# A change to a kernel

A Trainium2 kernel in raw Bass. Each change is traced through the code before it is run; then its result is given, and at the end why.

## The inputs

From the reference program:

~~~python
D_MODEL = 1024
BATCH = 1
SEQ = 256
DEPTH = 2
GRID_W = 64
CTX_LEN = 256
ROPE_THETA = 10000.0
NORM_EPS = 1e-6
SUBLN_EPS = 1e-5
LN_EPS = 1e-5
Q_BLOCK = 128
A_GROUPS = 8
A_WIDTH = D_MODEL // 2
A_GROUP_DIM = A_WIDTH // A_GROUPS
A_CHUNK = 128
B_HEADS = 4
B_HEAD_DIM = 64
B_V_DIM = 2 * B_HEAD_DIM
B_WIDTH = B_HEADS * B_V_DIM
B_QK = B_HEADS * 2 * B_HEAD_DIM
EVEN_IN = 3 * A_WIDTH + 2 * B_QK + 2 * B_WIDTH
EVEN_MIX = A_WIDTH + B_WIDTH
EVEN_SPLITS = (A_WIDTH, 2 * A_WIDTH, 3 * A_WIDTH, 3 * A_WIDTH + B_QK,
               3 * A_WIDTH + 2 * B_QK, 3 * A_WIDTH + 2 * B_QK + B_WIDTH)
C_HEADS = 8
C_NOPE = 128
C_ROPE = 64
C_V = 128
C_Q_RANK = 256
C_KV_RANK = 128
C_WIDTH = C_HEADS * C_V
ODD_IN = C_Q_RANK + C_KV_RANK + C_ROPE + C_WIDTH
ODD_SPLITS = (C_Q_RANK, C_Q_RANK + C_KV_RANK, C_Q_RANK + C_KV_RANK + C_ROPE)
N_EVEN = (DEPTH + 1) // 2
N_ODD = DEPTH // 2
F32 = jnp.float32
GLA_HEADS = 4
GLA_VW = D_MODEL // 2
GLA_DV = GLA_VW // GLA_HEADS
GLA_LORA = 16
def setup_inputs(seed=0):
    out = dict(first_inputs(seed))
    for name, value in second_inputs(seed + 1).items():
        if name != "x":
            out[name + "_2"] = value
    return out
def setup_inputs(seed=0):
    import zlib
    import numpy as np
    out = dict(_drawn_inputs(seed))
    spreads = {}
    factors = {'norm_w': 4.775,
     'ada_b': 3.534,
     'a_bs': 7.172,
     'a_ln_w': 7.886,
     'a_ln_b': 8.0,
     'b_lq1': 4.838,
     'b_lk1': 2.781,
     'b_lq2': 200.0,
     'b_lk2': 4.395,
     'b_subln_w': 6.906,
     'c_q_norm_w': 8.0,
     'c_kv_norm_w': 8.0,
     'gla_a_b_2': 4.827,
     'gla_norm_g_2': 4.761,
     'rwkv_w2_2': 8.0,
     'rwkv_a0_2': 3.099,
     'rwkv_k_k_2': 3.323,
     'rwkv_lnx_g_2': 2.803,
     'rwkv_lnx_b_2': 4.949}
    for name, (base, spread) in spreads.items():
        noise = np.random.default_rng([zlib.crc32(name.encode()), seed]).standard_normal(out[name].shape)
        drawn = base * np.exp(spread * noise) if base else spread * noise
        out[name] = __import__('jax').numpy.asarray(drawn.astype(out[name].dtype))
    for name, factor in factors.items():
        out[name] = (out[name] * factor).astype(out[name].dtype)
    return out
~~~

## The kernel

This version passes the check below. Parts that the changes do not touch are left out, as marked.

~~~python
import math
from contextlib import ExitStack, contextmanager
import numpy as np
import concourse.bass as bass
from concourse import mybir
F32 = mybir.dt.float32
F32R = mybir.dt.float32r
BF16 = mybir.dt.bfloat16
U32 = mybir.dt.uint32
ALU = mybir.AluOpType
ACT = mybir.ActivationFunctionType
AX_X = mybir.AxisListType.X
P = 128
D = 1024
KC = D // P
T = 256
TC = 512
SLOT = 2048
SLOTS = 4
WB = SLOT // KC
# ... lines 21 to 23 left out
BANKS = 8
A_W, A_G = 512, 8
B_H, B_D, B_V = 4, 64, 128
C_H, C_N, C_R, C_V, C_Q, C_KV = 8, 128, 64, 128, 256, 128
G_H, G_K, G_V, G_LORA, G_TAU = 4, 64, 128, 16, 16.0
R_H, R_N = 8, 64
CH = 64
# ... lines 31 to 36 left out
def axial_tables():
    t = np.arange(T)
    half = B_D // 2
# ... lines 40 to 49 left out
def constants():
    i = np.arange(P)
    tiles = lambda a: np.concatenate([a[:P], a[P:]], -1)
# ... lines 53 to 62 left out
    parts["axcos"], parts["axsin"] = tiles(ca), tiles(sa)
# ... lines 64 to 108 left out
NROWS = _o
class Steps:
    def __init__(self, sem):
        self.sem, self.n = sem, 0
    def step(self, ins):
        ins.then_inc(self.sem, 1)
        self.n += 1
        return self.n
    def settle(self, eng, n=None):
        eng.wait_ge(self.sem, self.n if n is None else n)
def spread(ap, axis, n):
    a = ap.unsqueeze(axis)
    shape = list(a.shape)
    shape[axis] = n
    return a.broadcast_to(shape)
class Core:
    def __init__(self, nc, ctx, dram):
# ... lines 126 to 130 left out
        self.bank = [ctx.enter_context(nc.psum_tensor(f"bank{b}", [P, BANK], F32)) for b in range(BANKS)]
        self.landed = [self.sem(f"weights_landed{s}") for s in range(SLOTS)]
        self.filled = self.sem("bank_filled")
        self.drained = {"act": self.sem("act_drained"), "dve": self.sem("dve_drained")}
# ... lines 135 to 140 left out
        self.ndrained = {"act": 0, "dve": 0}
# ... lines 142 to 150 left out
    def sb(self, name, shape, dt=F32):
        self.made[name] = self.made.get(name, 0) + 1
        if self.made[name] > 1:
            name = f"{name}_{self.made[name]}"
        return self.ctx.enter_context(self.nc.sbuf_tensor(name, shape, dt))
    @contextmanager
    def room(self):
        outer = self.ctx
        with ExitStack() as self.ctx:
            yield
        self.ctx = outer
    def sem(self, name):
        return self.whole.enter_context(self.nc.semaphore(name))
    def col(self, name, i=0, n=1):
        o = COL_AT[name][0] + i
        return self.cols[:, o:o + n] if o < COLS2 else self.cols1[:, o - COLS2:o - COLS2 + n]
    def feed(self, sync, count):
# ... lines 168 to 178 left out
    def ask_root(self, dve, x, scale, eps):
        dve.tensor_scalar(x, x, scale, eps, ALU.mult, ALU.add).then_inc(self.radicand, 1)
        self.asked += 1
        dve.wait_ge(self.rooted, self.asked)
        self.dve.step(dve.reciprocal(x, x))
        self.dve.settle(dve)
    def root(self, act, x):
        self.answered += 1
        act.wait_ge(self.radicand, self.answered)
        act.activation(x, x, ACT.Sqrt).then_inc(self.rooted, 1)
    def begin(self):
        self.taken_before = self.taken
# ... lines 191 to 197 left out
class Fills:
    def __init__(self, k, owners):
        self.k, self.owners = k, owners
        self.base = k.nfilled
        self.dbase = dict(k.ndrained)
# ... lines 203 to 207 left out
        k.ndrained.update(seen)
    def bank(self, n):
        return self.k.bank[n % BANKS]
    def wait_free(self, pe, n):
        if n >= BANKS:
            owner, count = self.count[n - BANKS]
            pe.wait_ge(self.k.drained[owner], count)
    def wait_drained(self, eng, n):
        owner, count = self.count[n]
        eng.wait_ge(self.k.drained[owner], count)
    def fill(self, ins):
        ins.then_inc(self.k.filled, 1)
# ... lines 220 to 222 left out
    def drain(self, n, ins):
        ins.then_inc(self.k.drained[self.owners[n]], 1)
class Split:
    def __init__(self, k, widths, ahead=False):
        self.k, self.widths = k, widths
# ... lines 228 to 249 left out
    def low(self, eng, h):
# ... lines 251 to 255 left out
        eng.tensor_tensor(k.lo[g % PARTS][:, 0:n], src, k.hi[g % PARTS][:, 0:n].bitcast(F32), ALU.subtract).then_inc(k.lo_ready, 1)
    def parts(self, pe, h):
        k, g, w = self.k, self.h0 + h, self.widths[h // PARTS]
# ... lines 259 to 263 left out
        mm.then_inc(self.k.consumed, 1)
    def wait_done(self, eng, h):
        eng.wait_ge(self.k.consumed, self.h0 + h + 1)
class Ahead:
    def __init__(self, k):
        self.split = Split(k, [k.plan[k.taken][1] // KC], ahead=True)
        k.split_ahead = PARTS
    def high(self, act):
        for h in range(PARTS):
            self.split.high(act, h)
# ... lines 274 to 280 stand in the diff
    with nc.Block() as block:
        k.begin()
        split = Split(k, widths)
        counts, seen = [], dict(k.ndrained)
        for b in range(n):
# ... lines 286 to 293 stand in the diff
                norm.tensor(pe)
            for b in range(n):
                if b >= 2:
                    for name in ("act", "dve"):
                        pe.wait_ge(k.drained[name], counts[b - 2][name])
                for part in range(PARTS):
                    w = split.parts(pe, PARTS * b + part)
                    if norm and b == 0:
                        norm.wait_chunk(pe, KC // PARTS * (part + 1) - 1)
                    for i, (kind, arg) in enumerate(outs(b)):
                        bank = k.bank[4 * (b % 2) + i]
                        groups = [(0, widths[b])] if kind == "token" else arg
                        for j, (f0, f1) in enumerate(groups):
                            for c in range(KC // PARTS):
                                cc = KC // PARTS * part + c
                                for q, (wp, xp) in enumerate(((0, 0), (0, 1), (1, 0))):
                                    if kind == "token":
                                        out, lhs, rhs = bank[:, 0:f1], x[xp][:, cc, arg * P:arg * P + P], w[wp][:, c, :]
                                    else:
                                        out, lhs, rhs = bank[0:f1 - f0, j * tokens:(j + 1) * tokens], w[wp][:, c, f0:f1], x[xp][:, cc, 0:tokens]
# ... lines 314 to 319 stand in the diff
                norm.squares(eng)
            for b in range(-1, n):
                for h in range(PARTS * (b + 1), PARTS * (b + 2)):
                    if h < PARTS * n and act:
                        split.high(eng, h)
                    if h < PARTS * n and low:
                        split.low(eng, h)
                if norm and b == -1 and name != "pool":
                    (norm.scalar if act else norm.vector)(eng)
                if b >= 0 and name != "pool":
                    for i in range(len(outs(b))):
# ... lines 331 to 336 stand in the diff
        @block.vector
        def _(dve):
            program("dve", dve)
        @block.gpsimd
        def _(pool):
            program("pool", pool)
        @block.sync
        def _(sync):
            for dst, src in loads:
                sync.dma_start(dst, src).then_inc(loaded, 16)
            k.feed(sync, n)
            if loads:
                sync.wait_ge(loaded, 16 * len(loads))
def copy(kind, eng, dst, src, func=ACT.Copy):
# ... lines 351 to 353 left out
def plan_columns(k, w, c0, c1):
    for c in range(c0, c1, WB):
        n = min(WB, c1 - c)
        k.plan.append((w.rearrange("(k p) n -> p k n", p=P)[:, :, c:c + n], KC * n))
def setup(k):
    nc, d = k.nc, k.d
    k.h = k.sb("residual", [P, KC, TC])
    k.ones = k.sb("ones", [P, P])
    k.cols1 = k.sb("cols1", [P, NCOLS - COLS2])
    loaded = k.sem("setup_loaded")
    with nc.Block() as block:
        k.begin()
        @block.sync
        def _(sync):
            sync.dma_start(k.cols[:, :], d["cols"][:, 0:COLS2]).then_inc(loaded, 16)
            sync.dma_start(k.cols1[:, :], d["cols"][:, COLS2:NCOLS]).then_inc(loaded, 16)
            k.feed(sync, 0)
        @block.scalar
        def _(act):
            o = CONST_AT["ident"][0]
            act.dma_start(k.ident[:, :], d["const"][:, o:o + P]).then_inc(loaded, 16)
            o = CONST_AT["ones"][0]
            act.dma_start(k.ones[:, :], d["const"][:, o:o + P]).then_inc(loaded, 16)
            act.dma_start(k.h[:, :, 0:T], d["xT"].rearrange("(k p) t -> p k t", p=P)).then_inc(loaded, 16)
            act.dma_start(k.h[:, :, T:TC], d["ctxT"].rearrange("(k p) t -> p k t", p=P)).then_inc(loaded, 16)
            act.wait_ge(loaded, 96)
def modulation(k):
# ... lines 381 to 383 left out
    with k.room():
# ... lines 385 to 387 left out
        ready, turned = k.sem("cond_ready"), k.sem("mod_turned")
        with nc.Block() as block:
# ... lines 390 to 392 left out
            def _(act):
                k.act.step(act.activation(cond[:, :, :].rearrange("p k c -> p (k c)"), k.col("cond", 0, 16), ACT.Silu))
                k.act.settle(act)
                act.activation(parts[:, :, 0:2], cond[:, :, :], ACT.Copy).then_inc(ready, 1)
                for h in range(PARTS * n):
                    split.high(act, h)
            @block.tensor
            def _(pe):
                pe.wait_ge(ready, 2)
                for b in range(n):
                    if b >= BANKS:
                        pe.wait_ge(k.drained["dve"], k.ndrained["dve"] + b - BANKS + 1)
                    for part in range(PARTS):
                        hi, lo = split.parts(pe, PARTS * b + part)
                        for c in range(KC // PARTS):
                            cc = KC // PARTS * part + c
                            pe.matmul(k.bank[b % BANKS][0:4, 0:WB], parts[:, cc, :], hi[:, c, :], start=(cc == 0), stop=False,
                                      skip_group_check=True)
# ... lines 411 to 413 left out
                for layer in range(2):
                    pe.wait_ge(k.drained["dve"], k.ndrained["dve"] + 12 * (layer + 1))
# ... lines 416 to 420 left out
            def _(dve):
                S = k.dve
                dve.wait_ge(ready, 1)
                dve.tensor_tensor(parts[:, :, 2:4], cond[:, :, :], parts[:, :, 0:2].bitcast(F32), ALU.subtract).then_inc(ready, 1)
                for b in range(n + 1):
# ... lines 426 to 428 left out
                    if b >= 1:
                        split.wait_done(dve, PARTS * b - 1)
                        dve.tensor_copy(rowed[:, b - 1, :], k.bank[(b - 1) % BANKS][0:4, 0:WB]).then_inc(k.drained["dve"], 1)
# ... lines 432 to 443 left out
            def _(sync):
                k.feed(sync, n)
        k.ndrained["dve"] += n
class RmsNorm:
    def __init__(self, k, layer, tokens, out, work):
        self.k, self.layer, self.tokens, self.out, self.work = k, layer, tokens, out, work
        self.squared, self.summed, self.scaled, self.rounded, self.ready = (
            k.sem(f"{s}_{layer}") for s in ("squared", "summed", "scaled", "rounded", "normed"))
        self.rstd = k.sb("rms_rstd", [P, tokens])
# ... lines 453 to 455 left out
    def tensor(self, pe):
        k = self.k
        for c in range(KC):
            pe.wait_ge(self.squared, c + 1)
            mm = pe.matmul(k.bank[7][:, 0:self.tokens], k.ones[:, :], self.work[:, c, 0:self.tokens], start=(c == 0), stop=(c == KC - 1))
        mm.then_inc(self.summed, 1)
    def scalar(self, act):
        k = self.k
        k.root(act, self.rstd[:, :])
        for c in range(KC):
# ... lines 466 to 475 left out
            act.activation(self.out[0][:, c, 0:self.tokens], x, ACT.Copy).then_inc(self.rounded, 1)
    def vector(self, dve):
# ... lines 478 to 483 left out
        for c in range(KC + 2):
            if c < KC:
                dve.tensor_tensor(self.work[:, c, 0:n], k.h[:, c, 0:n], self.rstd[:, :], ALU.mult).then_inc(self.scaled, 1)
            if c >= 2:
                dve.wait_ge(self.rounded, c - 1)
                dve.tensor_tensor(lo[:, c - 2, 0:n], self.work[:, c - 2, 0:n], hi[:, c - 2, 0:n].bitcast(F32), ALU.subtract).then_inc(self.ready, 1)
    def wait_chunk(self, pe, c):
        pe.wait_ge(self.ready, c + 1)
# ... lines 492 to 496 left out
        def _(pe):
            norm.tensor(pe)
        @block.gpsimd
        def _(pool):
            ahead.low(pool)
        @block.scalar
        def _(act):
            norm.squares(act)
            ahead.high(act)
            norm.scalar(act)
        @block.vector
        def _(dve):
            norm.vector(dve)
        @block.sync
        def _(sync):
            k.feed(sync, 0)
def project_out(k, src, tokens, update, name):
    per = 2 if tokens == T else 1
    outs = [("feature", [(0, P), (P, 2 * P)])] if per == 2 else [("feature", [(0, P)]), ("feature", [(P, 2 * P)])]
    project(k, src, tokens, [WB] * (D // WB), lambda b: outs,
            lambda kind, eng, b, i, bank: update(eng, 2 * b + i, bank), lambda b, i: "dve")
def to_feature_major(k, jobs, name, project_next=False):
# ... lines 519 to 521 left out
    with nc.Block() as block:
# ... lines 523 to 530 left out
        def _(pe):
            for n, (sources, _) in enumerate(jobs):
                fills.wait_free(pe, n)
                for j, s in enumerate(sources):
                    w = s.shape[1]
                    mm = pe.transpose(fills.bank(n)[0:w, j * P:j * P + P], s, k.ident[:, :])
                fills.fill(mm)
# ... lines 538 to 548 left out
        def _(dve):
            for n in range(0 if pairs else 1, len(jobs), 1 if pairs else 2):
                fills.wait_full(dve, n)
                if pairs:
                    dve.wait_ge(highs, n + 1)
                    fills.drain(n, dve.tensor_tensor(jobs[n][1][1], views(n), jobs[n][1][0].bitcast(F32), ALU.subtract))
# ... lines 555 to 557 left out
        def _(pool):
            if ahead:
                ahead.low(pool)
        @block.sync
        def _(sync):
            k.feed(sync, 0)
def rope_axial(eng, k, x, cos, sin, heads, tmp, S=None):
    S = S or k.pool
    xv = x.rearrange("p (h s e d) -> p (h s) e d", h=heads, s=2, e=2)
    tv = tmp.rearrange("p (h s e d) -> p (h s) e d", h=heads, s=2, e=2)
    x4 = x.rearrange("p (h s e d) -> p h s e d", h=heads, s=2, e=2)
    t4 = tmp.rearrange("p (h s e d) -> p h s e d", h=heads, s=2, e=2)
    s4 = sin.rearrange("p (s e d) -> p s e d", s=2, e=2)
    for s in range(2):
        for e in range(2):
            S.step(eng.tensor_tensor(t4[:, :, s, e, :], x4[:, :, s, 1 - e, :], spread(s4[:, s, e, :], 1, heads), ALU.mult))
    S.settle(eng)
    x3, t3 = x.rearrange("p (h d) -> p h d", h=heads), tmp.rearrange("p (h d) -> p h d", h=heads)
# ... lines 576 to 673 stand in the diff
    n_units = len(units)
    prob = k.sb("prob", [P, 3, 2, TC])
    pT = k.sb("pT", [P, 2, TC])
    mx = k.sb("mx", [P, 3, 2])
    sums = k.sb("sums", [P, 3, 2])
    ss = k.sb("ss", [P, len(units)])
    junk = k.sb("junk", [P, B_V])
    scored, maxed, exped = k.sem("scored"), k.sem("maxed"), k.sem("exped")
    combined, turned, turned_out = k.sem("combined"), k.sem("turned"), k.sem("turned_out")
    mixed, squared, finished = k.sem("attended"), k.sem("out_squared"), k.sem("finished")
    keys = lambda m: (0, TC) if m < 2 else (T, TC)
    with nc.Block() as block:
        k.begin()
        @block.tensor
        def _(pe):
# ... lines 689 to 706 left out
            def attend(u):
# ... lines 708 to 716 left out
                mm.then_inc(mixed, 1)
# ... lines 718 to 725 left out
        def _(act):
            for u in range(n_units + 4):
# ... lines 728 to 736 left out
                if 2 <= u <= n_units + 1:
# ... lines 738 to 740 left out
                    if w >= 2:
                        act.wait_ge(mixed, w - 1)
                    act.activation(pT[:, w % 2, 0:b - a], k.bank[4 * (w % 2) + 2][:, 0:b - a], ACT.Copy).then_inc(turned_out, 1)
                if u >= 4:
                    w = u - 4
                    act.wait_ge(mixed, w + 1)
# ... lines 747 to 754 left out
        def _(dve):
            S = k.dve
            def maxes(u):
# ... lines 758 to 764 left out
                dve.tensor_scalar(mx[:, u % 3, :], mx[:, u % 3, :], -(B_D ** -0.5), None, ALU.mult).then_inc(maxed, 1)
            def combine(u):
# ... lines 767 to 774 left out
                dve.scalar_tensor_tensor(out=p0, in0=p1, scalar=s[:, 1:2], in1=p0, op0=ALU.mult, op1=ALU.add).then_inc(combined, 1)
            def finish(u):
# ... lines 777 to 779 left out
                dve.tensor_tensor(out, k.bank[4 * (u % 2) + 3][:, 0:B_V], row("subln_w"), ALU.mult).then_inc(finished, 1)
# ... lines 781 to 796 left out
        def _(sync):
            k.feed(sync, 0)
def attention(k, units, n_keys, scores_of, value_of, scale, bias_of, store, name):
# ... lines 800 to 807 left out
    normed, turned, turned_out = k.sem(f"normed_{name}"), k.sem(f"turned_{name}"), k.sem(f"turned_out_{name}")
    mixed, stored = k.sem(f"attended_{name}"), k.sem(f"stored_{name}")
# ... lines 810 to 884 left out
        def _(pool):
            ahead.low(pool)
        @block.sync
        def _(sync):
            k.feed(sync, 0)
def odd_project(k, xn, cq, ckv, zT, norm):
    def outs(b):
# ... lines 892 to 894 left out
    def store(name, eng, b, i, bank):
# ... lines 896 to 900 left out
def latent_norms(k, cq, ckv, row, const):
    nc = k.nc
    tmp = k.sb("odd_tmp", [P, C_Q])
# ... lines 904 to 932 left out
        def _(act):
            k.root(act, ss[:, 0:2])
            k.root(act, ss[:, 2:6])
        @block.sync
        def _(sync):
            k.feed(sync, 0)
def odd_queries(k, cqT, ckvT, qnT, qr, knT, v):
    nc = k.nc
    with nc.Block() as block:
# ... lines 942 to 947 left out
        def piece(n):
# ... lines 949 to 957 left out
            m, half = divmod(i, 2)
            return v[:, m, 512 * half:512 * half + 512], bank[:, :]
        @block.tensor
        def _(pe):
            for n, (kind, g, i) in enumerate(jobs):
# ... lines 963 to 981 left out
                else:
                    m, half = divmod(i, 2)
# ... lines 984 to 988 left out
        def _(act):
            for n in range(0, len(jobs), 2):
                dst, src = piece(n)
                fills.wait_full(act, n)
                fills.drain(n, act.activation(dst, src, ACT.Copy))
        @block.vector
        def _(dve):
            for n in range(1, len(jobs), 2):
                dst, src = piece(n)
                fills.wait_full(dve, n)
                fills.drain(n, dve.tensor_copy(dst, src))
        @block.sync
        def _(sync):
            k.feed(sync, 3)
def rotate_queries(k, qr, const):
    nc = k.nc
    tmp = k.sb("qrope_tmp", [P, 2, C_H * C_R])
    with nc.Block() as block:
# ... lines 1007 to 1011 left out
        def _(pool):
            rotate(pool, k.pool, 0)
        @block.vector
        def _(dve):
            rotate(dve, k.dve, 1)
        @block.sync
        def _(sync):
            k.feed(sync, 0)
def load(k, name, pairs):
    nc = k.nc
    loaded = k.sem(f"loaded_{name}")
    with nc.Block() as block:
        k.begin()
        @block.sync
        def _(sync):
            k.feed(sync, 0)
        @block.scalar
        def _(act):
            for dst, src in pairs:
                act.dma_start(dst, src).then_inc(loaded, 16)
            act.wait_ge(loaded, 16 * len(pairs))
def first_block(k):
    nc, d = k.nc, k.d
    h = k.h
    def residual(layer):
        def update(dve, n, bank):
            for s in range(2):
                c, o, which = (n, h[:, n, s * T:s * T + T], s) if layer == 0 else (n + s, h[:, n + s, 0:T], 0)
                ins = dve.scalar_tensor_tensor(out=o, in0=bank[:, s * T:s * T + T], scalar=k.mod[:, layer, 16 + c, which:which + 1],
                                               in1=o, op0=ALU.mult, op1=ALU.add)
                if s == 0:
                    k.dve.step(ins)
            return ins
        return update
    with k.room():
        rows = k.sb("rows", [P, NROWS])
        consts = k.sb("consts", [P, 2 * 128])
        wsT = k.sb("wsT", [P, A_G, P])
# ... lines 1050 to 1057 stand in the diff
            mix = k.sb("mix", [P, 4, D])
            with k.room():
                proj = k.sb("proj", [P, 4, 7 * A_W])
# ... lines 1061 to 1069 stand in the diff
                for c0, dst in ((3 * A_W, qT), (4 * A_W, kT)):
                    for m in range(4):
                        jobs.append(([proj[:, m, c0 + P * f:c0 + P * f + P] for f in range(4)], dst[:, :, m * P:m * P + P]))
                to_feature_major(k, jobs, "even_qk")
                with k.room():
                    diff_attention(k, proj, qT, kT, row, nlam[:, :], mix)
            mixT = k.sb("mixT_hi", [P, KC, TC], F32R), k.sb("mixT_lo", [P, KC, TC], F32R)
            jobs = [([mix[:, m, 512 * g + P * f:512 * g + P * f + P] for f in range(4)],
                     tuple(x[:, 4 * g:4 * g + 4, m * P:m * P + P] for x in mixT)) for g in range(2) for m in range(4)]
            to_feature_major(k, jobs, "even_mix", True)
            project_out(k, mixT, TC, residual(0), "even")
        with k.room():
# ... lines 1082 to 1084 left out
            with k.room():
                xn = k.sb("xn1_hi", [P, KC, TC], F32R), k.sb("xn1_lo", [P, KC, TC], F32R)
                odd_project(k, xn, cq, ckv, zT, RmsNorm(k, 1, TC, xn, k.sb("square1", [P, KC, TC])))
            with k.room():
                latent_norms(k, cq, ckv, row, const)
            cqT = k.sb("cqT", [P, 2, T])
            ckvT = k.sb("ckvT", [P, 2, TC])
# ... lines 1092 to 1097 left out
            knT = k.sb("knT", [P, C_H, TC])
# ... lines 1099 to 1110 left out
            def store(dve, unit, bank):
                m, hd = unit
                t = slice(m * P, m * P + P)
                gated = zT[:, hd, t]
# ... lines 1115 to 1126 left out
class LayerNorm:
    def __init__(self, k, g, b, name, work):
        self.k, self.g, self.b = k, g, b
        self.y = k.y
        self.work, self.mean, self.rstd = work[:, 0:KC, :], work[:, KC, :], work[:, KC + 1, :]
        self.summed, self.centred, self.squared, self.scaled, self.rounded, self.ready = (
            k.sem(f"{s}_{name}") for s in ("ln_summed", "ln_centred", "ln_squared", "ln_scaled", "ln_rounded", "ln_ready"))
# ... lines 1134 to 1142 left out
    def squares(self, act):
        for c in range(KC):
            act.wait_ge(self.centred, c + 1)
            act.activation(self.work[:, c, :], self.y[:, c, :], ACT.Square).then_inc(self.squared, 1)
# ... lines 1147 to 1155 left out
    def final(self, act):
        k = self.k
        k.root(act, self.rstd)
        for c in range(KC):
            act.wait_ge(self.scaled, c + 1)
            x = self.work[:, c, :]
            act.activation(x, x, ACT.Identity, bias=k.col(self.b[0], self.b[1] + c), scale=k.col(self.g[0], self.g[1] + c)).then_inc(self.rounded, 1)
    def vector(self, dve, final=False):
        k, S = self.k, self.k.dve
# ... lines 1165 to 1167 left out
        for c in range(KC):
            dve.tensor_tensor(self.y[:, c, :], self.y[:, c, :], self.mean, ALU.subtract).then_inc(self.centred, 1)
# ... lines 1170 to 1174 left out
        for c in range(KC + 2):
            if c < KC:
                dve.tensor_tensor(self.work[:, c, :], self.y[:, c, :], self.rstd, ALU.mult).then_inc(self.scaled, 1)
# ... lines 1178 to 1182 left out
GLA_BLOCKS = [256, 256, 256, 256, 256, 256, 16]
RWKV_BLOCKS = [256] * 6 + [160]
RW = 2 * G_H * G_K + 2 * G_H * G_V + G_LORA
def recurrent_project(k, b, loads):
    widths = GLA_BLOCKS + RWKV_BLOCKS
    feature = [("feature", [(0, P), (P, 2 * P)])]
    def outs(blk):
# ... lines 1190 to 1194 left out
    def owner(blk, i):
        return "act" if blk in (0, 4, 5, 7, 9, 11) else "dve"
    def store(kind, eng, blk, i, bank):
# ... lines 1198 to 1208 left out
    project(k, (k.xh, k.xl), T, widths, outs, store, owner, loads=loads)
def recurrent_prepare(k, b, const):
# ... lines 1211 to 1229 left out
    with nc.Block() as block:
        k.begin()
        @block.gpsimd
        def _(pool):
            k.pool.step(shift_in(pool, k.pool, raw, shift, 8, 12))
            pool.wait_ge(exps, 3)
            k.pool.step(pool.tensor_tensor(A(b["gki"]), A(b["gk"]), A(b["gneg"]), ALU.mult))
            k.pool.step(pool.tensor_tensor(A(b["gko"]), A(b["gk"]), A(b["gout"]), ALU.mult))
            pool.wait_ge(exps, 4)
            k.pool.step(pool.tensor_tensor(A(b["rt"]), raw[:, 0:4, :], A(b["dec"]), ALU.mult))
# ... lines 1240 to 1295 left out
        def _(dve):
# ... lines 1297 to 1319 left out
            for f in range(2):
                ins = dve.tensor_tensor_scan(b["gla"][:, f, :], const("within"), b["gla"][:, f, :], 0.0, ALU.mult, ALU.add)
# ... lines 1322 to 1326 left out
            for f in range(2):
                x = b["gla"][:, f, :].rearrange("p (c t) -> p c t", t=CH)
                ins = dve.tensor_tensor(b["gout"][:, f, :].rearrange("p (c t) -> p c t", t=CH),
# ... lines 1330 to 1337 left out
            for f in range(4):
                ins = dve.tensor_tensor_scan(b["cum"][:, f, :], const("within"), b["la"][:, f, :], 0.0, ALU.mult, ALU.add)
# ... lines 1340 to 1373 left out
        def _(sync):
            k.feed(sync, 0)
def unit(m, h, heads):
    return m * heads + (h % 2) * (heads // 2) + h // 2
def chunk_matrices(k, b, mask):
# ... lines 1379 to 1381 left out
    kinds = [("XT", "bt", "at", "joinT1", 8), ("LT", "bt", "at", "before", 8), ("X", "at", "bt", "join1", 8),
# ... lines 1383 to 1389 left out
        def _(pool):
            pool.memset(b["Z"][:, :, :], 0.0).then_inc(filled, 1)
            for name in ("LT", "MakT", "MrkT", "AT", "S"):
                pool.memset(b[name][:, :, :], 0.0).then_inc(filled, 1)
            k.pool.step(pool.memset(k.ones, 1.0))
            k.pool.settle(pool)
        @block.scalar
        def _(act):
            for name in ("XT", "X"):
                act.activation(b[name][:, :, :], spread(k.ident[:, :], 1, 16), ACT.Copy).then_inc(copied, 1)
            act.wait_ge(filled, 1)
            zeros = b["Z"].rearrange("p a b -> p (a b)")[:, 0:P]
            act.activation(b["MrbT"][:, :, :], spread(zeros, 1, 16), ACT.Copy).then_inc(copied, 1)
# ... lines 1403 to 1422 left out
        def _(sync):
            k.feed(sync, 0)
# ... lines 1425 to 1429 left out
    for _ in levels:
# ... lines 1431 to 1459 left out
        def _(act):
            for i, _ in enumerate(levels):
                for g in range(4):
                    n = 12 * i + g
                    fills.wait_full(act, n)
                    fills.drain(n, act.activation(W[:, 4 * g:4 * g + 4, :], fills.bank(n)[:, :].rearrange("p (u t) -> p u t", u=4), ACT.Copy))
# ... lines 1466 to 1475 left out
        def _(sync):
            k.feed(sync, 0)
def recurrences(k, b):
# ... lines 1479 to 1483 left out
    outs, outs_out = k.sem("chunk_outputs"), k.sem("chunk_outputs_drained")
    rows = lambda h: slice(64 * (h % 2), 64 * (h % 2) + 64)
    half = lambda even, odd, h: k.bank[odd if h % 2 else even][:, (h // 2) * 64:(h // 2) * 64 + 64]
    parity = lambda x, q, n: x.rearrange("p (j q e) -> p j q e", q=2, e=n)[:, :, q, :]
    by_head = lambda x, n: x.rearrange("p (j e) -> p j e", e=n)
    with nc.Block() as block:
        k.begin()
        @block.tensor
        def _(pe):
# ... lines 1493 to 1502 left out
            for c in range(T // CH):
# ... lines 1504 to 1540 left out
                for h in range(8):
                    pe.matmul(half(2, 6, h)[r, :], b["rt"][rows(h), h // 2, t], b["Z"][rows(h), h // 2, :], start=False, stop=False,
                              skip_group_check=True)
# ... lines 1544 to 1571 left out
                S.step(dve.tensor_tensor(b["S"][:, :, :], b["S"][:, :, :], spread(b["gdec"][:, :, last], 2, P), ALU.mult))
                S.settle(dve)
                dve.wait_ge(s3, 2 * c + 1)
                dve.tensor_tensor(b["S"][:, :, :], b["S"][:, :, :], k.bank[5][:, 0:2 * P].rearrange("p (f e) -> p f e", f=2),
                                  ALU.add).then_inc(s3_out, 1)
# ... lines 1577 to 1596 left out
        def _(sync):
            k.feed(sync, 0)
# ... lines 1599 to 1601 left out
    ss, mean, var = k.small_f32[:, 0:8], k.small_f32[:, 8:24], k.small_f32[:, 24:40]
# ... lines 1603 to 1608 left out
        def _(act):
            k.root(act, ss[:, :])
            k.root(act, var[:, :])
# ... lines 1612 to 1643 left out
        def _(sync):
            k.feed(sync, 0)
# ... lines 1646 to 1668 left out
        const = lambda name: cpart[:, P + 2:P + 2 + T]
# ... lines 1670 to 1673 left out
        mix = k.sb("mix2", [P, 2, D])
# ... lines 1675 to 1748 left out
    half = cos.shape[1]
# ... lines 1750 to 1766 left out
        def _(dve):
            for m in range(2):
                rotate_halves(dve, k.dve, b["kw"][:, m, 0:I_D], 1, const("cosI", m), const("sinI", m), tmp_q)
                k.dve.step(dve.tensor_copy(b["ki2"][:, m, 0:I_D], b["kw"][:, m, 0:I_D]))
                k.dve.step(dve.tensor_copy(b["ki2"][:, m, I_D:2 * I_D], b["kw"][:, m, 0:I_D]))
                rotate_halves(dve, k.dve, b["q"][:, m, :], S_H, const("cosA", m), const("sinA", m), tmp_q)
                k.dve.step(dve.tensor_scalar(b["wi"][:, m, :], b["kw"][:, m, I_D:I_D + I_H], I_H ** -0.5 * I_D ** -0.5, None, ALU.mult))
        @block.gpsimd
        def _(pool):
            for m in range(2):
                rotate_halves(pool, k.pool, b["kv"][:, m, 0:S_D], 1, const("cosA", m), const("sinA", m), tmp_i)
                rotate_halves(pool, k.pool, b["qi"][:, m, :], I_H, const("cosI", m), const("sinI", m), tmp_i)
        @block.sync
        def _(sync):
            k.feed(sync, 0)
# ... lines 1782 to 1790 left out
        def _(pe):
            for n, (h, m) in enumerate(units):
                r = slice(64 * (h % 2), 64 * (h % 2) + 64)
                if n >= BANKS:
                    pe.wait_ge(rectified, n - BANKS + 1)
                pe.matmul(k.bank[n % BANKS][:, 0:T], b["qiT"][r, h // 2, m * P:m * P + P], b["ki2T"][r, :],
                          start=True, stop=True).then_inc(scored, 1)
        @block.scalar
        def _(act):
            for n, (h, m) in enumerate(units):
                act.wait_ge(scored, n + 1)
                if n >= 4:
                    act.wait_ge(used, n - 3)
                act.activation(relu[:, (n // 2) % 2, m, :], k.bank[n % BANKS][:, 0:T], ACT.Relu).then_inc(rectified, 1)
# ... lines 1805 to 1835 left out
        def _(sync):
            k.feed(sync, 0)
# ... lines 1838 to 1846 left out
            def const(name, m=None):
                o, n = CONST_AT[name]
                if m is None:
                    return cs[:, o - n0:o - n0 + n].rearrange("p (m t) -> p m t", m=2)
                return cs[:, o - n0 + m * (n // 2):o - n0 + (m + 1) * (n // 2)]
# ... lines 1852 to 1888 left out
HALF_J = P_N // 2
# ... lines 1890 to 1911 left out
        self.half = self.scratch(512).bitcast(U32).rearrange("p (m s n) -> p m s n", m=2, s=2)
# ... lines 1913 to 1916 left out
        self.gate = self.scratch(256).rearrange("p (m i n) -> p m i n", m=2, i=P_H)
# ... lines 1918 to 1943 left out
    def begin(self):
        k = self.k
        k.begin()
        self.b0, self.h0 = k.taken, k.nparts
        assert k.fed == self.b0 + SLOTS, "the ring is full of the first slots"
        k.taken += 2 * STREAM
        k.nparts += 2 * STREAM * PARTS
        k.free_at += [(k.lo_ready, self.h0 + PARTS * (b + 1)) for b in range(2 * STREAM)]
# ... lines 1952 to 2059 left out
    def down_slot(self, act, r, s, gated=False, last=False):
# ... lines 2061 to 2099 left out
        k, S = self.k, self.k.dve
        s, v16, i16, i16f, cand, best, pos, half, halff, pick, gate = (
            self.s, self.v16, self.i16, self.i16f, self.cand, self.best, self.pos, self.half, self.halff, self.pick, self.gate)
# ... lines 2103 to 2145 left out
        S, gate = self.k.dve, self.gate
# ... lines 2147 to 2153 left out
        k, S = self.k, self.k.dve
# ... lines 2155 to 2248 left out
    def gpsimd(self, pool):
        with pool.Fori(0, POOL_ROUNDS) as r:
            for s in range(ROUND):
                for q in range(PARTS):
                    self.low(pool, r, s, q)
        pool.wait_ge(self.applied, 2 * HALF_J)
        self.k.pool.step(pool.memset(self.k.ones, 1.0))
        self.k.pool.settle(pool)
# ... lines 2257 to 2278 left out
        norm = LayerNorm(k, ("mix_g", 8 * layer), ("mix_b", 8 * layer), f"mix{layer}", view(HALF_J, KC + 2))
# ... lines 2280 to 2284 left out
            def _(pe):
                peer.tensor(pe)
            @block.scalar
            def _(act):
                peer.scalar(act)
            @block.vector
            def _(dve):
                peer.vector(dve)
            @block.gpsimd
            def _(pool):
                peer.gpsimd(pool)
            @block.sync
            def _(sync):
                peer.sync(sync)
# ... lines 2299 to 2326 left out
    norm = LayerNorm(k, ("ffn_g", 8), ("ffn_b", 8), "ffn1", k.sb("ln_work", [P, KC + 2, T]))
# ... lines 2328 to 2331 left out
        def _(pe):
            norm.tensor(pe)
        @block.scalar
        def _(act):
            norm.squares(act)
            norm.final(act)
        @block.vector
        def _(dve):
            norm.vector(dve, final=True)
        @block.sync
        def _(sync):
            for c in range(0, KC, 2):
                sync.wait_ge(norm.rounded, c + 2)
                sync.dma_start(out.rearrange("(k p) t -> p k t", p=P)[:, c:c + 2, :], norm.work[:, c:c + 2, :]).then_inc(stored, 16)
            sync.wait_ge(stored, 16 * (KC // 2))
# ... lines 2347 to 2410 left out
~~~

## The check

Each version is built for the chip and then run in the instruction-level simulator with its race detector on. The run must end, and the outputs must be finite and agree with the reference within bounds. A version can fail by a data race, a semaphore race, a deadlock, NaN or inf, wrong values, a read of memory that it has not written, or a refusal by the build. The simulator fills memory that was never written with NaN and refuses most reads of bytes that still belong to an earlier tile.

## Change 1, to the kernel above

~~~diff
--- before.py
+++ after.py
@@ -274,7 +274,7 @@
     def low(self, pool):
         for h in range(PARTS):
             self.split.low(pool, h)
-def project(k, x, tokens, widths, outs, store, owner, low_on="pool", norm=None, loads=()):
+def project(k, x, tokens, widths, outs, store, owner, low_on="pool", norm=None, loads=(), beside=None):
     nc = k.nc
     n = len(widths)
     loaded = k.sem(f"loaded{k.taken}") if loads else None
@@ -286,8 +286,9 @@
             for i in range(len(outs(b))):
                 seen[owner(b, i)] += 1
             counts.append(dict(seen))
-        before = dict(k.ndrained)
         k.ndrained.update(seen)
+        if beside:
+            beside.begin(counts, loaded, 16 * len(loads))
         @block.tensor
         def _(pe):
             if norm:
@@ -314,6 +315,8 @@
                                     mm = pe.matmul(out, lhs, rhs, start=(j == 0 and cc == 0 and q == 0),
                                                    stop=(cc == KC - 1 and q == 2), skip_group_check=True)
                     split.done(mm)
+                if beside:
+                    beside.tensor(pe, b)
         def program(name, eng):
             act, low = name == "act", name == low_on
             if norm and act:
@@ -331,6 +334,8 @@
                         if owner(b, i) == name:
                             split.wait_done(eng, PARTS * b + PARTS - 1)
                             store(name, eng, b, i, k.bank[4 * (b % 2) + i]).then_inc(k.drained[name], 1)
+                if beside and b >= 0:
+                    {"act": beside.scalar, "dve": beside.vector, "pool": beside.gpsimd}[name](eng, b)
         @block.scalar
         def _(act):
             program("act", act)
@@ -576,98 +581,118 @@
     S.step(eng.tensor_tensor(x3, x3, spread(cos, 1, heads), ALU.mult))
     S.settle(eng)
     S.step(eng.tensor_tensor(x3, x3, t3, ALU.add))
-def even_project(k, xn, proj, norm):
+def even_project(k, xn, proj, norm, beside, loads):
     kinds = ["gelu"] * 4 + ["silu"] * 2 + ["copy"] * 6 + ["silu"] * 2
     def store(name, eng, b, i, bank):
         func = {"gelu": ACT.Gelu, "silu": ACT.Silu, "copy": ACT.Copy}[kinds[b]]
         return copy(name, eng, proj[:, i, b * WB:b * WB + WB], bank[:, 0:WB], func)
     project(k, xn, TC, [WB] * 14, lambda b: [("token", m) for m in range(TC // P)], store,
-            lambda b, i: "dve" if kinds[b] == "copy" else "act", norm=norm)
-def spatial_gating(k, proj, wsT, row, const, mix, lam):
-    nc = k.nc
-    tmp = k.sb("rope_tmp", [P, B_H * 2 * B_D])
-    vn = k.sb("vn", [P, 2, A_W])
-    stats = k.sb("stats", [P, 4, 6])
-    mean = k.sb("mean", [P, 4, 2])
-    rstd = k.sb("rstd", [P, 4])
-    lsum = k.sb("lsum", [P, 2])
-    lprod = k.sb("lprod", [P, 2 * B_D])
-    normed = k.sem("v_normed")
-    mixed = k.sem("v_mixed")
-    gated = k.sem("gated")
-    lams = k.sem("lambda_sums")
-    tiles = TC // P
-    with nc.Block() as block:
-        k.begin()
-        @block.gpsimd
-        def _(pool):
-            for m in range(T // P):
-                cos, sin = const("axcos")[:, m * B_D:m * B_D + B_D], const("axsin")[:, m * B_D:m * B_D + B_D]
-                for c0 in (3 * A_W, 4 * A_W):
-                    rope_axial(pool, k, proj[:, m, c0:c0 + 512], cos, sin, 2 * B_H, tmp[:, :])
-                    k.pool.settle(pool)
-        @block.tensor
-        def _(pe):
-            for m in range(tiles):
-                pe.wait_ge(normed, m + 1)
-                if m >= 2:
-                    pe.wait_ge(gated, m - 1)
-                for g in range(A_G):
-                    mm = pe.matmul(k.bank[m % 2][:, g * 64:g * 64 + 64], wsT[:, g, :], vn[:, m % 2, g * 64:g * 64 + 64],
-                                   start=True, stop=True)
-                mm.then_inc(mixed, 1)
-        @block.vector
-        def _(dve):
-            S = k.dve
-            def norm(m):
-                v = proj[:, m, A_W:2 * A_W]
-                x = vn[:, m % 2, :]
-                if m >= 2:
-                    dve.wait_ge(mixed, m - 1)
-                S.step(dve.tensor_scalar(x, v, mean[:, m, 0:1], rstd[:, m:m + 1], ALU.subtract, ALU.mult))
-                S.settle(dve)
-                S.step(dve.tensor_tensor(x, x, row("a_ln_w"), ALU.mult))
-                S.settle(dve)
-                dve.tensor_tensor(x, x, row("a_ln_b"), ALU.add).then_inc(normed, 1)
-            def gate(m):
-                dve.wait_ge(mixed, m + 1)
-                out = mix[:, m, 0:A_W]
-                o3 = out.rearrange("p (g d) -> p g d", g=A_G)
-                dve.tensor_tensor(o3, k.bank[m % 2][:, :].rearrange("p (g d) -> p g d", g=A_G),
-                                  spread(k.col("a_bs", 0, 8), 2, 64), ALU.add).then_inc(gated, 1)
-                dve.wait_ge(gated, m + 1)
-                S.step(dve.tensor_tensor(out, out, proj[:, m, 0:A_W], ALU.mult))
-                S.settle(dve)
-                S.step(dve.tensor_tensor(out, out, proj[:, m, 2 * A_W:3 * A_W], ALU.mult))
-            S.step(dve.tensor_tensor(lprod[:, :], row("lq1", 128), row("lk1", 128), ALU.mult))
-            S.settle(dve)
-            dve.tensor_reduce(lsum[:, :], lprod[:, :].rearrange("p (a b) -> p a b", a=2), AX_X, ALU.add).then_inc(lams, 1)
-            for m in range(tiles):
-                S.step(dve.bn_stats(stats[:, m, :], proj[:, m, A_W:2 * A_W]))
-            S.settle(dve)
-            for m in range(tiles):
-                S.step(dve.bn_aggr(mean[:, m, :], stats[:, m, :]))
-            S.settle(dve)
-            S.step(dve.tensor_copy(rstd[:, :], mean[:, :, 1]))
-            S.settle(dve)
-            k.ask_root(dve, rstd[:, :], 1.0, 1e-5)
-            norm(0)
-            for m in range(tiles):
-                if m + 1 < tiles:
-                    norm(m + 1)
-                gate(m)
-            dve.wait_ge(lams, 2)
-            S.step(dve.tensor_tensor(lam, lsum[:, 1:2], lsum[:, 0:1], ALU.subtract))
-            S.settle(dve)
-            S.step(dve.tensor_scalar(lam, lam, -(0.8 - 0.6 * math.exp(0.0)), None, ALU.add))
-        @block.scalar
-        def _(act):
-            act.wait_ge(lams, 1)
-            act.activation(lsum[:, :], lsum[:, :], ACT.Exp).then_inc(lams, 1)
-            k.root(act, rstd[:, :])
-        @block.sync
-        def _(sync):
-            k.feed(sync, 0)
+            lambda b, i: "dve" if kinds[b] == "copy" else "act", norm=norm, beside=beside, loads=loads)
+class SpatialGating:
+    def __init__(self, k, proj, wsT, row, const, mix, lam, rms):
+        self.rms = rms
+        self.k, self.proj, self.wsT, self.row, self.const, self.mix, self.lam = k, proj, wsT, row, const, mix, lam
+        self.tmp = mix[:, 0, A_W:2 * A_W]
+        self.vn = mix[:, 1:3, A_W:2 * A_W]
+        self.lprod = mix[:, 3, A_W:A_W + 2 * B_D]
+        self.stats = k.sb("stats", [P, 4, 6])
+        self.mean = k.sb("mean", [P, 4, 2])
+        self.rstd = k.sb("rstd", [P, 4])
+        self.lsum = k.sb("lsum", [P, 2])
+        self.normed, self.mixed, self.gated, self.lams = (k.sem(n) for n in ("v_normed", "v_mixed", "gated", "lambda_sums"))
+    def begin(self, counts, loaded, n_loaded):
+        self.counts, self.loaded, self.n_loaded = counts, loaded, n_loaded
+    def half(self, m, g):
+        b = (7, 8, 10, 11)[m]
+        return self.k.bank[4 * (b % 2) + g // 4][:, WB + (g % 4) * 64:WB + (g % 4) * 64 + 64]
+    def tensor(self, pe, b):
+        if b not in (7, 8, 10, 11):
+            return
+        m = (7, 8, 10, 11).index(b)
+        pe.wait_ge(self.loaded, self.n_loaded)
+        pe.wait_ge(self.normed, m + 1)
+        if m >= 2:
+            pe.wait_ge(self.gated, 2)
+        for g in range(A_G):
+            mm = pe.matmul(self.half(m, g), self.wsT[:, g, :], self.vn[:, m % 2, g * 64:g * 64 + 64], start=True, stop=True,
+                           skip_group_check=True)
+        mm.then_inc(self.mixed, 1)
+    def scalar(self, act, b):
+        if b == 5:
+            act.wait_ge(self.lams, 1)
+            act.activation(self.lsum[:, :], self.lsum[:, :], ACT.Exp).then_inc(self.lams, 1)
+            self.k.root(act, self.rstd[:, :])
+    def gpsimd(self, pool, b):
+        if b < 10:
+            return
+        k = self.k
+        m, c0 = (b - 10) // 2, (3 * A_W, 4 * A_W)[b % 2]
+        pool.wait_ge(self.loaded, self.n_loaded)
+        pool.wait_ge(k.drained["dve"], self.counts[9]["dve"])
+        cos, sin = self.const("axcos")[:, m * B_D:m * B_D + B_D], self.const("axsin")[:, m * B_D:m * B_D + B_D]
+        rope_axial(pool, k, self.proj[:, m, c0:c0 + 512], cos, sin, 2 * B_H, self.tmp)
+        k.pool.settle(pool)
+    def norm(self, dve, m):
+        S, x = self.k.dve, self.vn[:, m % 2, :]
+        if m >= 2:
+            dve.wait_ge(self.mixed, m - 1)
+        S.step(dve.tensor_scalar(x, self.proj[:, m, A_W:2 * A_W], self.mean[:, m, 0:1], self.rstd[:, m:m + 1], ALU.subtract, ALU.mult))
+        S.settle(dve)
+        S.step(dve.tensor_tensor(x, x, self.row("a_ln_w"), ALU.mult))
+        S.settle(dve)
+        dve.tensor_tensor(x, x, self.row("a_ln_b"), ALU.add).then_inc(self.normed, 1)
+    def gate(self, dve, m):
+        S, out = self.k.dve, self.mix[:, m, 0:A_W]
+        dve.wait_ge(self.mixed, m + 1)
+        o3 = out.rearrange("p (s g d) -> p s g d", s=2, g=4)
+        for s in range(2):
+            bank = self.k.bank[4 * ((7, 8, 10, 11)[m] % 2) + s][:, WB:2 * WB]
+            ins = dve.tensor_tensor(o3[:, s, :, :], bank.rearrange("p (g d) -> p g d", g=4),
+                                    spread(self.k.col("a_bs", 4 * s, 4), 2, 64), ALU.add)
+            if s == 0:
+                S.step(ins)
+        ins.then_inc(self.gated, 1)
+        S.settle(dve)
+        dve.wait_ge(self.gated, m + 1)
+        S.step(dve.tensor_tensor(out, out, self.proj[:, m, 0:A_W], ALU.mult))
+        S.settle(dve)
+        S.step(dve.tensor_tensor(out, out, self.proj[:, m, 2 * A_W:3 * A_W], ALU.mult))
+    def vector(self, dve, b):
+        k, S = self.k, self.k.dve
+        if b == 4:
+            dve.wait_ge(self.loaded, self.n_loaded)
+            dve.wait_ge(self.rms.ready, KC)
+            S.step(dve.tensor_tensor(self.lprod, self.row("lq1", 128), self.row("lk1", 128), ALU.mult))
+            S.settle(dve)
+            dve.tensor_reduce(self.lsum[:, :], self.lprod.rearrange("p (a b) -> p a b", a=2), AX_X, ALU.add).then_inc(self.lams, 1)
+            dve.wait_ge(k.drained["act"], self.counts[3]["act"])
+            for m in range(4):
+                S.step(dve.bn_stats(self.stats[:, m, :], self.proj[:, m, A_W:2 * A_W]))
+            S.settle(dve)
+            for m in range(4):
+                S.step(dve.bn_aggr(self.mean[:, m, :], self.stats[:, m, :]))
+            S.settle(dve)
+            S.step(dve.tensor_copy(self.rstd[:, :], self.mean[:, :, 1]))
+            S.settle(dve)
+            k.ask_root(dve, self.rstd[:, :], 1.0, 1e-5)
+        if b == 6:
+            self.norm(dve, 0)
+            self.norm(dve, 1)
+        if b == 8:
+            dve.wait_ge(k.drained["act"], self.counts[5]["act"])
+            self.gate(dve, 0)
+            self.norm(dve, 2)
+        if b == 9:
+            self.gate(dve, 1)
+            self.norm(dve, 3)
+        if b == 11:
+            self.gate(dve, 2)
+        if b == 12:
+            self.gate(dve, 3)
+            dve.wait_ge(self.lams, 2)
+            S.step(dve.tensor_tensor(self.lam, self.lsum[:, 1:2], self.lsum[:, 0:1], ALU.subtract))
+            S.settle(dve)
+            S.step(dve.tensor_scalar(self.lam, self.lam, -(0.8 - 0.6 * math.exp(0.0)), None, ALU.add))
 def diff_attention(k, proj, qT, kT, row, nlam, mix):
     nc = k.nc
     units = [(m, h) for m in range(TC // P) for h in range(B_H)]
@@ -1050,8 +1075,7 @@
         row = lambda name, n=None: rows[:, ROW_AT[name][0]:ROW_AT[name][0] + (n or ROW_AT[name][1])]
         const = lambda name: consts[:, 0:128] if name == "axcos" else consts[:, 128:256]
         o = CONST_AT["axcos"][0]
-        load(k, "rows1", [(rows[:, :], d["rows"].partition_broadcast(P)), (consts[:, :], d["const"][:, o:o + 256]),
-                          (wsT[:, :, :], d["a_wsT"])])
+        loads = [(rows[:, :], d["rows"].partition_broadcast(P)), (consts[:, :], d["const"][:, o:o + 256]), (wsT[:, :, :], d["a_wsT"])]
         modulation(k)
         nlam = k.sb("nlam", [P, 1])
         with k.room():
@@ -1061,9 +1085,8 @@
                 with k.room():
                     xn = k.sb("xn_hi", [P, KC, TC], F32R), k.sb("xn_lo", [P, KC, TC], F32R)
                     work = mix.rearrange("p m n -> p (m n)").rearrange("p (c t) -> p c t", c=KC)
-                    even_project(k, xn, proj, RmsNorm(k, 0, TC, xn, work))
-                with k.room():
-                    spatial_gating(k, proj, wsT, row, const, mix, nlam[:, :])
+                    rms = RmsNorm(k, 0, TC, xn, work)
+                    even_project(k, xn, proj, rms, SpatialGating(k, proj, wsT, row, const, mix, nlam[:, :], rms), loads)
                 qT = k.sb("qT", [P, B_H, TC])
                 kT = k.sb("kT", [P, B_H, TC])
                 jobs = []
~~~

### Trace

1. Hunks in order.
- `project` gains `beside`; the unused `before` goes; `beside.begin(counts, loaded, 16 * len(loads))` is added.
- TensorE calls `beside.tensor(pe, b)` after block b's matmuls; ACT, DVE and Pool call their hooks after block b's stores.
- `spatial_gating` becomes `SpatialGating`. `tmp`, `vn` and `lprod` move into `mix[:, :, 512:1024]`. The gating matmuls move to columns 256:512 of banks 0, 1, 4 and 5. `normed`, `mixed`, `gated` and `lams` are kept.
- The `rows1` load block goes; its three DMAs become `loads` of `project`, with target 48.
- The separate gating block goes, and with it its block boundary.

2. Loads. Does every reader of `rows`, `consts` and `wsT` wait? DVE at b = 4, PE at b = 7 and Pool at b = 10 each run `wait_ge(self.loaded, self.n_loaded)`, and 48 is the full count of three DMAs. The printed lines of `modulation` and `RmsNorm` use `k.col`, `cond` and `k.h`, not these tensors; some of their lines are left out. The suspicion closes on those three waits.

3. Aliasing with `work`. `work` is all of `mix`, and chunk c covers `mix[:, c // 2, 512 * (c % 2):]`. So `tmp`, `vn` and `lprod` are chunks 1, 3 and 5, and 7. The last reads of `work` are the `lo` subtractions that increment `ready`. DVE runs `wait_ge(self.rms.ready, KC)` before its first write at b = 4, and later DVE writes follow it. Pool writes `tmp` after `drained["dve"] >= counts[9]["dve"]`, which DVE reaches long after. Every alias is written before it is read: `lprod` at b = 4, `vn` in `norm`, `tmp` in `rope_axial`. No fault.

4. `proj` columns. Block b writes columns 256b to 256b + 256. The value columns 512:1024 are blocks 2 and 3, owned by ACT, and `bn_stats` waits on `counts[3]["act"]`. The gate reads 0:512 and 1024:1536, blocks 0, 1, 4 and 5, covered by `counts[5]["act"]` at b = 8. Rope touches 1536:2560, blocks 6 to 9, covered by `counts[9]["dve"]`. Pool's trips are b = 10: (m 0, 1536), 11: (0, 2048), 12: (1, 1536), 13: (1, 2048), the same four calls as before. All are ordered.

5. Deadlock? DVE at b = 4 increments `lams` and `radicand`, then waits for `rooted`. ACT answers at b = 5, after its stores of block 5. Those need PE's block 5, which needs the lows from Pool and `counts[3]`, whose DVE part is still the base value. PE at b = 7 waits for `normed >= 1`, given by DVE at b = 6 after block 6's stores. PE at b = 10 needs `normed >= 3` (DVE b = 8) and `gated >= 2` (DVE b = 9, after block 9 and `mixed >= 2`). Pool at b = 10 has already issued the lows of block 11. No cycle forms.

6. Semaphore counts. `mixed` reaches 1, 2, 3, 4 after blocks 7, 8, 10, 11. `gated` reaches 1 to 4 at DVE b = 8, 9, 11, 12. `lams` goes to 1 on DVE and to 2 on ACT. Each wait value has a single possible increment.

7. Written-bits. A gating matmul with `start=True` clears the bits of its whole bank, but it is issued after block b's group in that bank has ended, and the data stays. The next projection group starts with `start=True` at `cc == 0 and q == 0`. Values are unharmed.

8. Banks for m = 0. `half(0, g)` uses b = 7, so `4 * (7 % 2) + g // 4` gives banks 4 and 5, columns 256:512. Block 7's projection outputs sit in banks 4 to 7, columns 0:256. DVE drains them after `split.wait_done(eng, PARTS * b + PARTS - 1)`, which is met by block 7's last matmul: `store(name, eng, b, i, k.bank[4 * (b % 2) + i])`.
Does PE's gating write wait for that drain? `tensor` waits only on `loaded` and `self.normed >= m + 1`. `normed >= 1` was given at DVE b = 6, before the stores of block 7. No `drained` wait stands in `tensor`. So once block 7's last matmul ends, PE writes bank 4 at columns 256:512 while DVE reads bank 4 at columns 0:256, all 128 partitions, and no semaphore orders them. The Trainium skill, "PSUM — Partial Sum Buffer", states that two engines on one bank and quadrant collide even at disjoint columns, and that PSUM is to be guarded by bank, not by address. This is an unordered bank conflict.

9. The same for the other trips. For m = 1, b = 8 writes banks 0 and 1; `normed >= 2` also comes from DVE b = 6, so DVE's copies of block 8 from banks 0 and 1 are unordered with it. For m = 2, b = 10 waits for `gated >= 2`, given at DVE b = 9, before the block 10 drain of banks 0 and 1. For m = 3, b = 11 waits for `normed >= 4`, also from b = 9, and meets the block 11 drain of banks 4 and 5. All four trips conflict.

10. The gate reads. `gate(dve, 0)` runs at DVE b = 8, after block 8's stores, and reads banks 4 and 5 at columns 256:512. PE's block 9 writes banks 4 to 7 after only `counts[7]`, which precedes the gate. A second conflict follows, PE write against DVE read. `gate(dve, 1)` at b = 9 reads banks 0 and 1 while block 10 may write them after `counts[8]`. `gate(dve, 2)` meets block 12 and `gate(dve, 3)` meets block 13 likewise; there ACT's later drains of blocks 12 and 13 touch the same banks, with no wait on `gated`.

11. Same-address reuse. m = 2 rewrites the columns read by `gate(dve, 1)`, and m = 3 those read by `gate(dve, 0)`. `pe.wait_ge(self.gated, 2)` follows the second read of gate 1, and with it DVE's earlier reads: the first read of gate 1 and both of gate 0. `vn[:, 0]` is rewritten in `norm(dve, 2)` after `mixed >= 1`, and `vn[:, 1]` after `mixed >= 2`. By address these are ordered, so the fault lies at bank level only.

12. Legality and space. The gate's `tensor_tensor` has one PSUM input of shape [128, 4, 64] and an SBUF spread of `a_bs`. Pool touches SBUF only. The matmul output is [128, 64] fp32 within one bank, given a bank of 512 columns as in the old eight groups of 64. New SBUF beside `xn` is 24 + 8 + 4 + 2 floats per partition, which is small; the total cannot be formed.

13. Weighing. Loads, aliases, counts and values hold, and no deadlock appears. The first fault met is that of step 8: after block 7, TensorE writes banks 4 and 5 while VectorE drains the same banks, with no ordering on any schedule. Steps 9 and 10 repeat it. The forecast is a data race in the form of a PSUM bank conflict.

Verdict before the run: it fails with a data race (chance of passing: 14 in 100).

### Result

The version failed with a data race.

~~~text
PsumBankConflict: PSUM bank conflict (core 0): DVE READ(bank4) and the earlier PE WRITE(bank4) both use PSUM bank 4, partitions 0-31, and nothing orders them: the earlier instruction is PE instruction #1212 and engine DVE is only synchronized with PE instructions through #1208.
Prior Instruction I-2206 :  PE Matmult out=[dt.float32@bank4_set+448:[[512, 128], [1, 64]]] in=[dt.float32@mix_set+1728:[[4096, 128], [1, 64]], dt.float32@wsT_set+384:[[1024, 128], [1, 128]]] start_tensor_calc=True stop_tensor_calc=True tile_size=(128, 128) tile_position=(0, 0) 
Current Instruction I-3241 : DVE TensorCopy wait:S[w_consumed]>=128 out=[dt.float32@proj_set+1792:[[14336, 128], [1, 256]]] in=[dt.float32@bank4_set:[[512, 128], [1, 256]]]  update:S[dve_drained]++1
~~~

## Trying a fix

Steps 8 to 10 found it. TensorCopy I-3241 is block 7's store (proj+1792 = 7 * 256); I-2206 is gating matmul g = 3 (bank4+448, mix+1728). `tensor` needs the `drained` count before writing, and `gated` before the next block reuses those banks.

~~~diff
--- before.py
+++ after.py
@@ -607,4 +607,6 @@
         return self.k.bank[4 * (b % 2) + g // 4][:, WB + (g % 4) * 64:WB + (g % 4) * 64 + 64]
     def tensor(self, pe, b):
+        if b in (9, 12):
+            pe.wait_ge(self.gated, 2 if b == 9 else 4)
         if b not in (7, 8, 10, 11):
             return
@@ -612,4 +614,5 @@
         pe.wait_ge(self.loaded, self.n_loaded)
         pe.wait_ge(self.normed, m + 1)
+        pe.wait_ge(self.k.drained["dve"], self.counts[b]["dve"])
         if m >= 2:
             pe.wait_ge(self.gated, 2)
@@ -618,4 +621,6 @@
                            skip_group_check=True)
         mm.then_inc(self.mixed, 1)
+        if b in (8, 11):
+            pe.wait_ge(self.gated, m)
     def scalar(self, act, b):
         if b == 5:
~~~

Blocks 7, 8, 10 and 11 are all drained by DVE, so `counts[b]["dve"]` covers their reads. PE then waits for `gated` 1, 2, 3 and 4 before blocks 9, 10, 12 and 13. Each gate needs only matmuls already issued, so no cycle forms, and ACT's drains of blocks 12 and 13 follow too. The risk is a fault hidden behind this one, in left-out lines or in the aliases of `mix`; it appears small. Chance of passing: 88 in 100.

The patched version passed the check.

The run confirms the cause and the forecast, in the simulator (the patched version was not run on a chip). The patch is a cure: both pairs of accesses now have an order. TensorE gives up running the gating matmuls beside the drain; `counts[b]["dve"]` covers all four stores of block b, although two would do. `pe.wait_ge(self.gated, 2)` at m >= 2 is now redundant. No run tested the `drained` and `gated` waits apart.

## Why change 1 failed

The rule comes from the Trainium skill, "PSUM — Partial Sum Buffer": two engines may not use one bank and quadrant unordered, even at disjoint columns. In the original kernel TensorE returned to a bank only after `counts[b - 2]`, and gating had a block of its own. On a chip an overlap raises `PSUM_COLLISION` and corrupts the reads, by the PSUM page (not run on a chip).

The trace in hindsight. Step 8 decided it, and the facts it rests on hold. The conflicts of steps 9 and 10 follow from the code, but the first run stopped before them, so no message shows them; the patched version orders those pairs too. Steps 2 and 3 rested partly on left-out lines of `modulation` and `RmsNorm`, and step 12 on the unprinted `BANK` and space total. The patched version keeps those loads, aliases and tensors and passed, which settles them for the simulator.

To carry over. When added matmuls borrow the free columns of a PSUM bank that another engine drains, check that the drain and those matmuls are ordered, by a wait on one side or the other. Check also that the bank's next writer waits for every reader of the borrowed columns.
